# A change to a kernel

A Trainium2 kernel in raw Bass. Each change is traced through the code before it is run; then its result is given, and at the end why.

## The inputs

From the reference program:

~~~python
D_MODEL = 1024
BATCH = 1
SEQ = 1024
DEPTH = 1
GRID_W = 64
CTX_LEN = 256
D_MIX = 1024
D_FOURIER = 256
N_FOURIER_GROUPS = 4
FOURIER_GROUP = D_FOURIER // N_FOURIER_GROUPS
HEAD_DIM = 64
N_NA_HEADS = 12
D_NA = N_NA_HEADS * HEAD_DIM
NA_ROWS_MAX = 8
NA_COLS = 16
ROPE_THETA = 10000.0
N_GROUPS = 4
EXPERTS_PER_GROUP = 8
N_EXPERTS = N_GROUPS * EXPERTS_PER_GROUP
TOP_K = 2
D_EXPERT = 512
MOE_BLOCK = 128
N_MOD = 6
D_IN_PROJ = D_FOURIER + 3 * D_NA
EPS = 1e-6
kernel_name = "hymba_fnet_natten_hmoe_dit"
_drawn_inputs = setup_inputs
def setup_inputs(seed: int = 0) -> dict:
    key = jax.random.key(seed)
    ks = jax.random.split(key, 20)
    f32 = jnp.float32
    nrm = lambda k, shape, s: jax.random.normal(k, shape, f32) * s
    return {
        "x": nrm(ks[0], (BATCH, SEQ, D_MODEL), 1.0),
        "c": nrm(ks[1], (BATCH, D_MODEL), 1.0),
        "ctx": nrm(ks[2], (BATCH, CTX_LEN, D_MODEL), 1.0),
        "c_ctx": nrm(ks[3], (D_MODEL,), 1.0),
        "w_ada": nrm(ks[4], (DEPTH, D_MODEL, N_MOD * D_MODEL), 0.5 * D_MODEL ** -0.5),
        "b_ada": nrm(ks[5], (DEPTH, N_MOD * D_MODEL), 0.02),
        "g_norm1": 1.0 + nrm(ks[6], (DEPTH, D_MODEL), 0.05),
        "w_in": nrm(ks[7], (DEPTH, D_MODEL, D_IN_PROJ), D_MODEL ** -0.5),
        "w_fmix": nrm(ks[8], (DEPTH, D_FOURIER, D_FOURIER), D_FOURIER ** -0.5),
        "rpb": nrm(ks[9], (DEPTH, N_NA_HEADS, 2 * NA_ROWS_MAX - 1, 2 * NA_COLS - 1), 0.2),
        "g_out": 1.0 + nrm(ks[10], (DEPTH, D_MIX), 0.05),
        "w_out": nrm(ks[11], (DEPTH, D_MIX, D_MODEL), D_MIX ** -0.5),
        "g_norm2": 1.0 + nrm(ks[12], (DEPTH, D_MODEL), 0.05),
        "w_router_group": nrm(ks[13], (DEPTH, D_MODEL, N_GROUPS), D_MODEL ** -0.5),
        "w_router_expert": nrm(ks[14], (DEPTH, D_MODEL, N_EXPERTS), D_MODEL ** -0.5),
        "w_gate": nrm(ks[15], (DEPTH, N_EXPERTS, D_MODEL, D_EXPERT), D_MODEL ** -0.5),
        "w_up": nrm(ks[16], (DEPTH, N_EXPERTS, D_MODEL, D_EXPERT), D_MODEL ** -0.5),
        "w_down": nrm(ks[17], (DEPTH, N_EXPERTS, D_EXPERT, D_MODEL), D_EXPERT ** -0.5),
        "g_final": 1.0 + nrm(ks[18], (D_MODEL,), 0.05),
    }
def setup_inputs(seed=0):
    import zlib
    import numpy as np
    out = dict(_drawn_inputs(seed))
    spreads = {}
    factors = {'g_norm1': 3.441, 'rpb': 3.594, 'g_out': 3.268, 'g_norm2': 2.883}
    for name, (base, spread) in spreads.items():
        noise = np.random.default_rng([zlib.crc32(name.encode()), seed]).standard_normal(out[name].shape)
        drawn = base * np.exp(spread * noise) if base else spread * noise
        out[name] = __import__('jax').numpy.asarray(drawn.astype(out[name].dtype))
    for name, factor in factors.items():
        out[name] = (out[name] * factor).astype(out[name].dtype)
    return out
~~~

## The kernel

This version passes the check below. Parts that the changes do not touch are left out, as marked.

~~~python
from contextlib import ExitStack
import numpy as np
import concourse.bass as bass
from concourse import mybir
F32 = mybir.dt.float32
F32R = mybir.dt.float32r
BF16 = mybir.dt.bfloat16
I32 = mybir.dt.int32
ALU = mybir.AluOpType
ACT = mybir.ActivationFunctionType
AX = mybir.AxisListType
P = 128
D = 1024
KD = D // P
N = 1024
NT = N // P
L = 256
# ... lines 18 to 30 left out
LOC = KR * KC
# ... lines 32 to 37 left out
NEG = -1.0e30
LOWEST = -3.0e38
START = 1
CAP = P
OVB = 16
RC = 224
CHUNKS, CHUNK = 6, 2048
RING = 4
SPLITS = 5
LISTED = 27
AWAKE = 32
NORMS = [(0, 2), (2, 2), (4, 3), (7, 1)]
class Counter:
    def __init__(self, engine, sem, base=0):
        self.engine, self.sem, self.base, self.n = engine, sem, base, 0
    def on(self, engine):
        self.engine = engine
        return self
    def step(self, instruction):
        instruction.then_inc(self.sem, 1)
        self.n += 1
        self.engine.wait_ge(self.sem, self.base + self.n)
class Buffers:
    pass
class Arrays:
    def __init__(self, d):
        self.vecs, self.w_ada, self.x_nat, self.x_perm, self.ctx = d["vecs"], d["w_ada"], d["x_nat"], d["x_perm"], d["ctx"]
        self.w_in, self.w_fmix, self.w_out, self.w_router, self.rpb = d["w_in"], d["w_fmix"], d["w_out"], d["w_router"], d["rpb"]
        self.w_gate, self.w_up, self.w_down, self.g_final = d["w_gate"], d["w_up"], d["w_down"], d["g_final"]
        self.ident, self.chan, self.dft, self.rope, self.ropeq, self.rot, self.mask = (
            d["ident"], d["chan"], d["dft"], d["rope"], d["ropeq"], d["rot"], d["mask"])
        self.before, self.route_c = d["before"], d["route_c"]
class Mem:
    def __init__(self, nc, stack):
        self.nc, self.stack = nc, stack
    def sb(self, name, shape, dt=F32):
        return self.stack.enter_context(self.nc.sbuf_tensor(name, shape, dt))
    def ps(self, name, shape, dt=F32):
        return self.stack.enter_context(self.nc.psum_tensor(name, shape, dt))
    def sem(self, name):
        return self.stack.enter_context(self.nc.semaphore(name))
def halves_of(x):
    return x.rearrange("p (c n) -> p c n", c=2)
def first_tiles(nc, m, a, s):
    with ExitStack() as stack:
        t = Mem(nc, stack)
        rows = a.vecs.shape[0]
        vrow = t.sb("vrow", [rows, P])
        junk = t.sb("junk", [P, D])
        flat = t.sb("flat", [P, 512])
        part = t.sb("part", [P, 2, KD])
        p_v, p_c = t.ps("p_v", [P, 512]), t.ps("p_c", [P, 4, P])
        p_r = t.ps("p_r0", [P, 512])
        p_t = [t.ps(f"p_t{b}", [P, 512]) for b in range(4)]
        vecs_in, w_in = t.sem("vecs_in"), [t.sem(f"wa_in{b}") for b in range(4)]
        vecs_t, cond_ok, consts_ok = t.sem("vecs_t"), t.sem("cond_ok"), t.sem("consts_ok")
        multiplied, flat_ok, columns, mods = t.sem("multiplied"), t.sem("flat_ok"), t.sem("columns"), t.sem("mods")
        turned, moved_a, moved_v = t.sem("turned"), t.sem("moved_a"), t.sem("moved_v")
        cond = s.cond[:].rearrange("p (w k) -> p k w", w=2)
        with nc.Block(no_gpsimd_drain=True) as block:
            @block.sync
            def _(sp):
                def latents(g):
                    src = a.x_nat[g * 256:(g + 1) * 256, :]
                    sp.dma_start(s.x1[:, 2 * g:2 * g + 2, :], src.rearrange("(t p) n -> p t n", p=P)).then_inc(s.x_in[g], 16)
                sp.dma_start(vrow[:], a.vecs).then_inc(vecs_in, 16)
                sp.dma_start(s.ident[:], a.ident).then_inc(vecs_in, 16)
                latents(0)
                for k in range(KD):
                    if k >= 4:
                        sp.wait_ge(multiplied, k - 3)
                    sp.dma_start(s.raw[k % 4][:], a.w_ada[k * P:(k + 1) * P, 0:2 * D]).then_inc(w_in[k % 4], 16)
                for h in range(2):
                    c0 = DF + 2 * DN + h * DN // 2
                    sp.dma_start(s.wv[:, :, h * DN // 2:(h + 1) * DN // 2],
                                 a.w_in[:, c0:c0 + DN // 2].rearrange("(k p) n -> p k n", p=P)).then_inc(s.wv_in[h], 16)
                for g in range(1, 4):
                    latents(g)
                sp.dma_start(s.xc[:], a.ctx.rearrange("(t p) n -> p t n", p=P)).then_inc(s.x_in[4], 16)
            @block.gpsimd
# ... lines 118 to 124 stand in the diff
                act.activation(s.cond[:], s.vcol[:, 48:64], ACT.Silu).then_inc(cond_ok, 1)
                act.wait_ge(consts_ok, 3)
                squares(act, s, junk, 0)
                scale_row(act, s, 0)
                for u in range(4):
# ... lines 130 to 137 stand in the diff
                dve.wait_ge(vecs_t, 1)
                dve.tensor_copy(s.vcol[:], p_v[:, 0:rows]).then_inc(cond_ok, 1)
                inverse_roots(dve, c, s, 0)
                scale_row(dve, s, 1)
                for u in range(4):
# ... lines 143 to 159 stand in the diff
                pe.transpose(p_v[:, 0:rows], vrow[:], s.ident[0:rows, 0:rows]).then_inc(vecs_t, 1)
                def modulation(k):
                    pe.wait_ge(w_in[k % 4], 16 * (k // 4 + 1))
                    for g in range(4):
                        last = pe.matmul(p_r[32 * g:32 * g + 2, :], cond[:, k, :], s.raw[k % 4][:, g * 512:(g + 1) * 512],
# ... lines 165 to 170 stand in the diff
                for k in range(KD):
                    if k >= 4:
                        pe.wait_ge(moved_a if k % 2 == 0 else moved_v, k // 2 - 1)
                    for i in range(2):
                        last = pe.transpose(p_t[k % 4][:, i * P:(i + 1) * P], s.x1[:, i, k * P:(k + 1) * P], s.ident[:])
                    last.then_inc(turned, 1)
                for k in range(3, KD):
                    modulation(k)
                pe.wait_ge(flat_ok, 4)
                for q in range(4):
                    last = pe.transpose(p_c[:, q, 0:98], flat[0:98, q * P:(q + 1) * P], s.ident[0:98, 0:98])
                last.then_inc(columns, 1)
def token_tile(s, i):
    return s.x1[:, i, :] if i < NT else s.xc[:, i - NT, :]
def squares(act, s, junk, g):
    act.wait_ge(s.x_in[g], 16)
    for i in (2 * g, 2 * g + 1):
        act.activation(junk[:], token_tile(s, i), ACT.Square, accum_out=s.ss0[:, i:i + 1]).then_inc(s.squared, 1)
        act.wait_ge(s.squared, i + 1)
    pair = slice(2 * g, 2 * g + 2)
    act.activation(s.root0[:, pair], s.ss0[:, pair], ACT.Sqrt, scale=1.0 / D, bias=s.epsb[:, 0:1]).then_inc(s.rooted, 1)
def inverse_roots(dve, c, s, g):
    pair = slice(2 * g, 2 * g + 2)
    dve.wait_ge(s.rooted, g + 1)
    c.step(dve.reciprocal(s.rstd0[:, pair], s.root0[:, pair]))
    newton(dve, c, s.rstd0[:, pair], s.ss0[:, pair], s.tmp0[:, pair], D, n=1)
    dve.sem_inc(s.inverted, 1)
def scale_row(engine, s, i):
    x = token_tile(s, i)
    if i % 2 == 0:
        engine.wait_ge(s.inverted, i // 2 + 1)
        engine.activation(x, x, ACT.Copy, scale=s.rstd0[:, i:i + 1]).then_inc(s.normed, 1)
    else:
        engine.tensor_scalar(x, x, s.rstd0[:, i:i + 1], None, ALU.mult).then_inc(s.normed, 1)
def newton(dve, c, r, ss, tmp, width, n=None):
    rr, tt, sq = (r[:], tmp[:], ss[:]) if n is None else (r, tmp, ss)
    c.step(dve.tensor_tensor(tt, rr, rr, ALU.mult))
    c.step(dve.tensor_scalar(sq, sq, 1.0 / width, EPS, ALU.mult, ALU.add))
    c.step(dve.tensor_tensor(tt, tt, sq, ALU.mult))
    c.step(dve.tensor_scalar(tt, tt, -0.5, 1.5, ALU.mult, ALU.add))
    c.step(dve.tensor_tensor(rr, rr, tt, ALU.mult))
def project_values(nc, m, a, s):
    with ExitStack() as stack:
        t = Mem(nc, stack)
        wv = s.wv
        wf = t.sb("wf", [P, KD, DF])
        junk = t.sb("junk2", [P, D])
        vrow = [t.sb(f"v_row{b}", [P, DN]) for b in range(2)]
        fmix = t.sb("fmix", [P, 2, DF])
        chan = t.sb("chan", [P, 2, P])
        ab = t.sb("ab", [P, 2, 2 * DF])
        gg = s.x1[:, 0:2, :].rearrange("p a (b n) -> p (a b) n", b=2)
        ft = s.x1[:, 4:6, :]
        dft = [s.raw[b][:, 0:NT * P].rearrange("p (n c m) -> p n c m", n=NT // 2, c=2) for b in range(2)]
        half = N // 2
        plus, minus = (s.raw[2][:, w * N:(w + 1) * N].rearrange("p (c n) -> p c n", c=2) for w in range(2))
        middle = s.raw[1][:, NT * P:(NT + 2) * P].rearrange("p (c n) -> p c n", c=2)
        wa = [t.sb(f"wa2{b}", [P, 2, D]) for b in range(2)]
        acc = [t.sb(f"acc2{b}", [P, D]) for b in range(2)]
        tmp = t.sb("tmp2", [P, KD])
        p_v = [t.ps(f"p_v{b}", [P, 2, 512]) for b in range(2)]
        p_f = [t.ps(f"p_f{b}", [P, 512]) for b in range(2)]
        p_m = t.ps("p_m", [P, 512])
        wv_in = s.wv_in
        turned, mod_a, mod_v = t.sem("turned2"), t.sem("mod_a"), t.sem("mod_v")
        wf_in, fm_in = t.sem("wf_in"), t.sem("fm_in")
        wa_in = [t.sem(f"wa2_in{b}") for b in range(2)]
        dft_in = [t.sem(f"dft_in{b}") for b in range(2)]
        v_out = [t.sem(f"v_out{b}") for b in range(2)]
        values, values_moved = t.sem("values"), t.sem("values_moved")
        four, four_moved = t.sem("four"), t.sem("four_moved")
        accs, modsum, modmoved = t.sem("accs2"), t.sem("modsum"), t.sem("modmoved")
        folded = t.sem("folded")
        AB, FT, G = 2, 6, 10
        with nc.Block(no_gpsimd_drain=True) as block:
            @block.sync
            def _(sp):
                sp.dma_start(wf[:], a.w_in[:, 0:DF].rearrange("(k p) n -> p k n", p=P)).then_inc(wf_in, 16)
                sp.dma_start(fmix[:], a.w_fmix.rearrange("(k p) n -> p k n", p=P)).then_inc(fm_in, 16)
                sp.dma_start(chan[:], a.chan.rearrange("c p n -> p c n")).then_inc(fm_in, 16)
                for b in range(2):
                    sp.dma_start(dft[b][:], a.dft[b].rearrange("(n p) c m -> p n c m", p=P)).then_inc(dft_in[b], 16)
                for w in range(2):
                    pair_weights(sp, a, s, 0, w)
                for u in range(16):
                    j, k = 2 + u // 4, 2 * (u % 4)
                    if u >= 2:
                        sp.wait_ge(accs, 2 * (u - 1))
                    src = a.w_ada[k * P:(k + 2) * P, j * D:(j + 1) * D]
                    sp.dma_start(wa[u % 2][:], src.rearrange("(k p) n -> p k n", p=P)).then_inc(wa_in[u % 2], 16)
                for i in range(2, NT):
                    sp.wait_ge(four, G + i - 1)
# ... lines 263 to 273 left out
                    pool.memset(minus[:, c, 0:1], 0.0).then_inc(folded, 1)
                    pool.tensor_copy(middle[:, c, 0:1], ft[:, c, half:half + 1]).then_inc(folded, 1)
            @block.scalar
            def _(act):
                def fourier(u):
                    act.wait_ge(four, u + 1)
                    src = p_f[u % 2]
                    if u < AB:
                        act.activation(ab[:, u, :], src[:], ACT.Copy).then_inc(four_moved, 1)
                    elif u < FT:
                        c_, h = (u - 2) // 2, (u - 2) % 2
                        act.activation(ft[:, c_, h * 512:(h + 1) * 512], src[:], ACT.Copy).then_inc(four_moved, 1)
                    elif u < G:
                        act.activation(gg[:, u - FT, :], src[:], ACT.Copy).then_inc(four_moved, 1)
                    else:
                        act.activation(s.fout[:, u - G, :], src[:, 0:DF], ACT.Copy).then_inc(four_moved, 1)
                def modulate(g, k, src):
                    sh, sc = (0, 1) if g < 4 else (2, 3)
                    act.activation(s.ht[:, k, g * 256:(g + 1) * 256], src, ACT.Identity,
                                   scale=s.cols[:, sc, k:k + 1], bias=s.cols[:, sh, k:k + 1]).then_inc(mod_a, 1)
                def tokens(g):
                    squares(act, s, junk, g)
                    scale_row(act, s, 2 * g)
                    for r in range(2):
                        act.wait_ge(turned, 4 * (g - 1) + 2 * r + 1)
                        for e in range(2):
                            modulate(g, 4 * r + e, p_f[0][:, e * 256:(e + 1) * 256])
                for k in (0, 1, 4, 5):
                    modulate(0, k, s.ht[:, k, 0:256])
                for i in range(NT + 2):
                    if i < 4:
                        tokens(i + 1)
                    act.wait_ge(values, i + 1)
                    if i >= 2 and i < NT:
                        act.wait_ge(v_out[i % 2], 16 * (i // 2))
                    dst = vrow[i % 2][:] if i < NT else s.vctx[:, i - NT, :]
                    act.activation(dst.rearrange("p (c n) -> p c n", c=2), p_v[i % 2][:, :, 0:DN // 2], ACT.Copy).then_inc(values_moved, 1)
                    if i < NT:
                        act.wait_ge(values_moved, i + 1)
                        act.dma_start(a.v_rows[i * P:(i + 1) * P, :], vrow[i % 2][:]).then_inc(v_out[i % 2], 16)
                for u in range(G + NT):
                    fourier(u)
                for b in range(2):
                    act.wait_ge(v_out[b], 16 * (NT // 2))
            @block.vector
            def _(dve):
                c = s.chain.on(dve)
                n = 0
                def modulation(u):
                    nonlocal n
                    j = u // 4
                    dve.wait_ge(wa_in[u % 2], 16 * (u // 2 + 1))
                    for k in (2 * (u % 4), 2 * (u % 4) + 1):
                        dst, cc = acc[j % 2], s.cond[:, k:k + 1]
                        if k == 0:
                            if j >= 2:
                                dve.wait_ge(modsum, j - 1)
                            dve.tensor_scalar(dst[:], wa[u % 2][:, k % 2, :], cc, None, ALU.mult).then_inc(accs, 1)
                        else:
                            dve.wait_ge(accs, n)
                            dve.scalar_tensor_tensor(dst[:], wa[u % 2][:, k % 2, :], cc, dst[:], ALU.mult, ALU.add).then_inc(accs, 1)
                        n += 1
                def modulation_out(j):
                    dve.wait_ge(modsum, j + 1)
                    if j == 2:
                        c.step(dve.tensor_tensor(tmp[:], p_m[:, 0:KD], s.vcol[:, 32:40], ALU.add))
                        dve.scalar_tensor_tensor(s.scale2[:], tmp[:], 1.0, s.vcol[:, 72:80], ALU.add, ALU.mult).then_inc(modmoved, 1)
                    else:
                        dst = {0: s.gate1, 1: s.shift2, 3: s.gate2}[j]
                        dve.tensor_tensor(dst[:], p_m[:, 0:KD], s.vcol[:, 8 * (2 + j):8 * (3 + j)], ALU.add).then_inc(modmoved, 1)
                def modulate(g, k, src):
                    sh, sc = (0, 1) if g < 4 else (2, 3)
                    dve.tensor_scalar(s.ht[:, k, g * 256:(g + 1) * 256], src, s.cols[:, sc, k:k + 1], s.cols[:, sh, k:k + 1],
                                      ALU.mult, ALU.add).then_inc(mod_v, 1)
                def tokens(g):
                    inverse_roots(dve, c, s, g)
                    scale_row(dve, s, 2 * g + 1)
                    for r in range(2):
                        dve.wait_ge(turned, 4 * (g - 1) + 2 * r + 2)
                        for e in range(2):
# ... lines 354 to 362 stand in the diff
                modulation_out(3)
            @block.tensor
            def _(pe):
                def turn(g):
                    pe.wait_ge(s.normed, 2 * g + 2)
                    for r in range(2):
                        for b in range(2):
                            pe.wait_ge((mod_a, mod_v)[b], 4 * g + 2 * r)
                            for e in range(2):
                                k = 4 * r + 2 * b + e
                                for i in range(2):
                                    last = pe.transpose(p_f[b][:, e * 256 + i * P:e * 256 + (i + 1) * P],
# ... lines 375 to 381 stand in the diff
                        pe.wait_ge(values_moved, i - 1)
                    for h in range(2):
# ... lines 384 to 389 stand in the diff
                def modulation_sum(j):
                    pe.wait_ge(accs, 8 * (j + 1))
                    if j >= 1:
                        pe.wait_ge(modmoved, j)
                    src = acc[j % 2]
                    for k in range(KD):
                        last = pe.matmul(p_m[:, k:k + 1], src[:, k * P:(k + 1) * P], s.ones[:, 0:1], start=True, stop=True)
                    last.then_inc(modsum, 1)
                def fourier(u):
                    if u >= 2:
                        pe.wait_ge(four_moved, u - 1)
                    dst = p_f[u % 2]
                    if u < AB:
                        for c in range(2):
                            last = pe.matmul(dst[:, c * DF:(c + 1) * DF], chan[:, c, :], fmix[:, u, :], start=True, stop=True)
                    elif u < FT:
                        c, h = (u - 2) // 2, (u - 2) % 2
                        for k in range(KD):
                            last = pe.matmul(dst[:], wf[:, k, c * P:(c + 1) * P], s.ht[:, k, h * 512:(h + 1) * 512],
                                             start=(k == 0), stop=(k == KD - 1))
                    elif u < G:
                        i = u - FT
                        pe.wait_ge(folded, 11)
                        rows = slice(i * P, (i + 1) * P)
                        for c in range(2):
                            pe.matmul(dst[:, 0:DF], plus[:, c, rows], ab[:, c, 0:DF], start=(c == 0), stop=(c == 1))
                        for c in range(2):
                            last = pe.matmul(dst[:, DF:], minus[:, c, rows], ab[:, c, DF:], start=(c == 0), stop=(c == 1 and i > 0))
                        if i == 0:
                            for c in range(2):
                                last = pe.matmul(dst[:, DF:], middle[:, c, :], ab[:, c, 0:DF], start=False, stop=(c == 1))
                    else:
                        i = u - G
                        pe.wait_ge(four_moved, G)
                        pe.wait_ge(dft_in[i % 2], 16 * (i // 2 + 1))
                        for n in range(NT // 2):
                            for c in range(2):
                                last = pe.matmul(dst[:, 0:DF], dft[i % 2][:, n, c, :], gg[:, n, c * DF:(c + 1) * DF],
                                                 start=(n + c == 0), stop=(n == NT // 2 - 1 and c == 1))
                    last.then_inc(four, 1)
                for i in range(NT + 2):
                    value_tile(i)
                    if i < 4:
                        turn(i + 1)
                pe.wait_ge(fm_in, 32)
                pe.wait_ge(wf_in, 16)
                fourier(0)
                fourier(1)
                modulation_sum(0)
                for u in range(2, 6):
                    if u == 4:
                        modulation_sum(1)
                    fourier(u)
                modulation_sum(2)
                modulation_sum(3)
                for u in range(FT, G + NT):
                    fourier(u)
def pair_weights(sp, a, s, hp, w):
    src = a.w_in[:, DF + w * DN + hp * P:DF + w * DN + (hp + 1) * P]
    sp.dma_start(s.wqk[:, :, w, :], src.rearrange("(k p) n -> p k n", p=P)).then_inc(s.wqk_in[w], 16)
def attention(nc, m, a, s):
    TILES = [(half, j) for j in range(4) for half in range(2)]
    STEPS = HP * NT
    with ExitStack() as stack:
        t = Mem(nc, stack)
        rope, ropeq = s.x1[:, 0:2, :], s.x1[:, 2:4, :]
        qp, qr = [s.x1[:, 4 + b, :] for b in range(2)], [s.x1[:, 6 + b, :] for b in range(2)]
        kr = [s.raw[0][:, b * N:(b + 1) * N] for b in range(2)]
        kc = [s.raw[1][:, b * L:(b + 1) * L] for b in range(2)]
        plain, spart, square = (s.raw[1][:, g * 512:(g + 1) * 512] for g in range(1, 4))
        vh = s.raw[2][:].rearrange("p (g n) -> p g n", g=16)
        wqk, w_in = s.wqk, s.wqk_in
        wo = s.arena[:, 0:KD * D].rearrange("p (k n) -> p k n", k=KD)
        rot = t.sb("rot", [P, P])
        mask = t.sb("mask", [P, 6, LOC], BF16)
        table = t.sb("table", [P, NT, 2 * LOC + L])
        prob = [t.sb(f"prob{b}", [P, 2, KEYS]) for b in range(2)]
        probt = [t.sb(f"probt{b}", [P, 2 * KEYS + P]) for b in range(2)]
        top = [t.sb(f"top{b}", [P, 2]) for b in range(2)]
        rsum = [t.sb(f"rsum{b}", [P, 2]) for b in range(2)]
# ... lines 470 to 491 left out
        with nc.Block() as block:
# ... lines 493 to 535 left out
            def _(pool):
# ... lines 537 to 540 left out
                def add_mask(hp, g):
                    pool.wait_ge(tab_in[g], 128 * (hp + 1))
                    for h in range(2):
                        c0 = h * (LOC + L)
                        part = table[:, 4 * g:4 * g + 4, c0:c0 + LOC]
                        pool.tensor_tensor(part, part, mask[:, 2 * g:2 * g + 4, :], ALU.add).then_inc(masked, 1)
                def add_squares(hp, g):
# ... lines 548 to 551 left out
                    part = s.acc[:].rearrange("p (h n) -> p h n", h=2)[:, :, 2 * g * P:2 * (g + 1) * P]
                    pool.tensor_tensor(part, part, square.rearrange("p (h n) -> p h n", h=2), ALU.add).then_inc(summed, 1)
# ... lines 554 to 565 left out
            def _(act):
                def take(hp, g):
# ... lines 568 to 572 left out
                    if g < 2:
                        grid = src[:].rearrange("p (r j c) -> p j r c", r=QR, j=4)[:, :, ::-1, ::-1]
                        tile = qp[b][:, g * 512:(g + 1) * 512].rearrange("p (j r c) -> p j r c", r=QR, j=4)
                        act.activation(tile, grid, ACT.Copy, scale=HD ** -0.5).then_inc(proj_moved, 1)
                    elif g < 4:
                        act.wait_ge(roped, 4 * hp + (3 if g == 3 else 0))
                        act.activation(plain, src[:], ACT.Copy).then_inc(proj_moved, 1)
                    else:
                        act.activation(kc[b], src[:, 0:L], ACT.Copy).then_inc(proj_moved, 1)
# ... lines 582 to 584 left out
                def move_turned(n):
# ... lines 586 to 588 left out
                    act.activation(probt[n % 2][:, 0:512], p_t[:, 0:512], ACT.Copy).then_inc(pt_act, 1)
                def gain(hp, g):
                    u = 2 * hp + g
                    part = nat_part(hp, g)
# ... lines 593 to 595 left out
                    act.activation(square.rearrange("p (h n) -> p h n", h=2), part, ACT.Square).then_inc(squared, 1)
                    act.wait_ge(squared, NT + 2 * u + 1)
                    act.activation(part, part, ACT.Copy, scale=s.vcol[:, 82 + hp:83 + hp]).then_inc(squared, 1)
# ... lines 599 to 619 left out
            def _(dve):
# ... lines 621 to 660 left out
                def invert(n):
                    dve.wait_ge(exped, 2 * n + 2)
                    c.step(dve.reciprocal(rinv[n % 2][:], rsum[n % 2][:]))
                    dve.tensor_copy(spread[n % 2][:].rearrange("p (h d) -> p h d", h=2),
                                    rinv[n % 2][:].unsqueeze(2).to_broadcast([P, 2, HD])).then_inc(inverted, 1)
# ... lines 666 to 698 left out
            def _(pe):
                def project(hp, g, part=None):
                    w = 0 if g < 2 else 1
                    dst = p_o if hp == 0 and g % 2 == 1 else p_j
                    if g in (0, 2) and part in (None, 0):
# ... lines 704 to 706 left out
                    elif hp >= 1 and part == 0:
                        pe.wait_ge(proj_moved, 5 * hp)
                        pe.wait_ge(spun, 4 * hp + g)
                    cols = slice((g % 2) * 512, (g % 2 + 1) * 512) if g < 4 else slice(N, N + L)
                    ks = range(KD) if part is None or g == 4 else range(4 * part, 4 * part + 4)
                    for k in ks:
                        last = pe.matmul(dst[:, 0:cols.stop - cols.start], wqk[:, k, w, :], s.ht[:, k, cols],
# ... lines 714 to 803 left out
def mix_and_route(nc, m, a, s):
    RUNS = 5
    with ExitStack() as stack:
# ... lines 807 to 815 left out
        before, ones_b = t.sb("before", [P, P], BF16), t.sb("ones_b", [P, P], BF16)
# ... lines 817 to 828 left out
        p_l, p_r = t.ps("p_l", [P, 512]), t.ps("p_r", [P, 512])
# ... lines 830 to 841 left out
        both = t.sb("both", [P, NT + 1, NE], BF16)
# ... lines 843 to 848 left out
        with nc.Block(no_gpsimd_drain=True) as block:
# ... lines 850 to 868 left out
            def _(pool):
# ... lines 870 to 872 left out
                c.step(pool.memset(both[:, NT:NT + 1, :], 0.0))
                pool.wait_ge(c_in, 48)
                c.step(pool.tensor_tensor(wrs[:], wr[:], s.scale2[:].unsqueeze(2).to_broadcast([P, KD, NG + NE]), ALU.mult))
                pool.wait_ge(chosen, 1)
                for d in range(2):
                    pool.tensor_tensor(code[:, :, d, :], one_e.rearrange("p (k e) -> p k e", e=NE),
                                       digits[:, 2 * NT * d:2 * NT * (d + 1)].unsqueeze(2).to_broadcast([P, 2 * NT, NE]), ALU.mult).then_inc(coded, 1)
# ... lines 880 to 886 left out
            def _(act):
                def move(run):
                    act.wait_ge(turned, 2 * run + 1)
                    if run in rows:
                        act.activation(rows[run][:, 0:512], p_t[0][:], ACT.Copy).then_inc(t_act, 1)
                    else:
                        g = half_of[run]
                        act.activation(ft[:, 0, g * 512:(g + 1) * 512], p_t[0][:], ACT.Copy, scale=s.vcol[:, 80:81]).then_inc(t_act, 1)
# ... lines 895 to 903 left out
                def move_x(n):
# ... lines 905 to 907 left out
                    act.activation(xt[n % 2][:, 0:4, :], p_t[0][:].rearrange("p (k q) -> p k q", k=4), ACT.Copy).then_inc(t_act, 1)
# ... lines 909 to 941 left out
            def _(dve):
# ... lines 943 to 945 left out
                def norm_groups():
                    dve.wait_ge(sums_ok, 1)
                    ts(ss[:, 1, :], p_r[:, 0:NT], 1.0 / DN, None, ALU.mult).then_inc(sums_ok, 1)
# ... lines 949 to 955 left out
                def move(run):
# ... lines 957 to 959 left out
                    else:
                        g = half_of[run]
                        ts(ft[:, 1, g * 512:(g + 1) * 512], p_t[1][:], s.vcol[:, 81:82], None, ALU.mult).then_inc(t_dve, 1)
# ... lines 963 to 1013 left out
                step(tt(lg[:], p_l[:, 0:NT * (NG + NE)].rearrange("p (i n) -> p i n", i=NT),
                        rstd[:, 2, :].unsqueeze(2).to_broadcast([P, NT, NG + NE]), ALU.mult))
                step(tt(lg[:], lg[:], p_l[:, NT * (NG + NE):(NT + 1) * (NG + NE)].unsqueeze(1).to_broadcast([P, NT, NG + NE]), ALU.add))
                def bc(x, n):
                    return x.unsqueeze(2).to_broadcast([P, NT, n])
# ... lines 1019 to 1029 left out
                step(tt(lpart[:], lge, goh[:].unsqueeze(2).to_broadcast([P, NT, EPG, NG]), ALU.mult))
# ... lines 1031 to 1037 left out
                for k in range(2):
                    step(tt(halves[:, k].rearrange("p (i g e) -> p i g e", i=NT, g=NG), goh[:].unsqueeze(3).to_broadcast([P, NT, NG, EPG]),
                            eoh[:, k].unsqueeze(2).to_broadcast([P, NT, NG, EPG]), ALU.mult))
                tt(both[:, 0:NT, :].rearrange("p i e -> p (i e)"), halves[:, 0], halves[:, 1], ALU.add).then_inc(chosen, 1)
# ... lines 1042 to 1046 left out
                step(tt(pick[:].rearrange("p (k i) e -> p k (i e)", k=2), halves, p_r[:, 0:NT * NE].unsqueeze(1).to_broadcast([P, 2, NT * NE]), ALU.mult))
# ... lines 1048 to 1058 left out
                step(dve.tensor_copy(total, p_r[:, NT * NE:(NT + 1) * NE]))
            @block.tensor
            def _(pe):
                def spread(run, cols):
                    pe.wait_ge(t_act, run)
                    pe.wait_ge(t_dve, run)
                    for b in range(2):
                        for k in range(4):
                            last = pe.transpose(p_t[b][:, k * P:(k + 1) * P], cols[:, 4 * b + k:4 * b + k + 1].to_broadcast([P, P]), s.ident[:])
# ... lines 1068 to 1106 left out
                def route_shift():
                    pe.wait_ge(pool_ok, 4)
                    for k in range(KD):
                        last = pe.matmul(p_l[:, NT * 36:(NT + 1) * 36], s.shift2[:, k:k + 1].to_broadcast([P, P]), wr[:, k, :],
                                         start=(k == 0), stop=(k == KD - 1))
                    last.then_inc(logits, 1)
                for n in range(NT):
                    last = pe.matmul(p_r[:, n:n + 1], s.acc[:, n * P:(n + 1) * P], s.ones[:, 0:1], start=True, stop=True)
# ... lines 1115 to 1145 left out
                flat = both[:].rearrange("p i e -> p (i e)")
                pe.matmul(p_r[:, 0:(NT + 1) * NE], before[:], flat, start=True, stop=False)
                for d in range(1, NT + 1):
                    last = pe.matmul(p_r[:, d * NE:(NT + 1) * NE], ones_b[:], flat[:, 0:(NT + 1 - d) * NE], start=False, stop=(d == NT))
# ... lines 1150 to 1168 left out
class ExpertTiles:
    def __init__(self, t, s):
# ... lines 1171 to 1180 left out
        self.tokens, self.rows = t.sb("tokens", [CAP, 1], I32), t.sb("rows", [CAP, 1], I32)
# ... lines 1182 to 1186 left out
class OverTables:
# ... lines 1188 to 1222 left out
    def owners(self, pool, c, s):
        tt, ts, now, other = pool.tensor_tensor, pool.tensor_scalar, self.upto, self.spent
        ends = self.wide[0:1, 0:OVB * NE].rearrange("p (b e) -> p b e", b=OVB)
        c.step(tt(ends, now[0:1, :].unsqueeze(1).to_broadcast([1, OVB, NE]), self.iota[0:1, 0:OVB].unsqueeze(2).to_broadcast([1, OVB, NE]), ALU.subtract))
# ... lines 1227 to 1231 left out
    def starts(self, pool, c):
        U, tt = 2 * NT, pool.tensor_tensor
        pick = self.wide[:, 0:U * NE].rearrange("p (u e) -> p u e", u=U)
        c.step(tt(pick, self.one_e.rearrange("p (u e) -> p u e", u=U), self.first.unsqueeze(1).to_broadcast([P, U, NE]), ALU.mult))
# ... lines 1236 to 1241 left out
    def blocks(self, pool, c):
# ... lines 1243 to 1248 left out
        c.step(tt(hit, self.start.unsqueeze(2).to_broadcast([P, U, OVB]), self.iota[:, 0:OVB].unsqueeze(1).to_broadcast([P, U, OVB]), ALU.subtract))
        c.step(ts(hit, hit, 0.0, None, ALU.is_equal))
        for d in range(2):
            c.step(tt(self.code[:, :, d, :], hit, self.digits[:, U * d:U * (d + 1)].unsqueeze(2).to_broadcast([P, U, OVB]), ALU.mult))
# ... lines 1253 to 1289 left out
def main_experts(nc, t, a, s, x, q):
# ... lines 1291 to 1296 left out
    with nc.Block(no_gpsimd_drain=True) as block:
# ... lines 1298 to 1341 left out
        def _(act):
            def split(n, j):
                i = place[n, j]
                act.wait_ge(loaded[j], 16 * (n + 1))
                if i >= SPLITS:
                    act.wait_ge(used, i - SPLITS + 1)
                act.activation(x.high[i % SPLITS][:], x.raw[j][:, :], ACT.Copy).then_inc(high_ok, 1)
            def x_split(n):
# ... lines 1350 to 1352 left out
                act.activation(x.x_high[:], x.p_x[:], ACT.Copy).then_inc(x_high, 1)
            def h_split(n):
# ... lines 1355 to 1357 left out
                act.activation(x.h_high[:], x.p_h[:], ACT.Copy).then_inc(h_high, 1)
            def move_y(n):
# ... lines 1360 to 1362 left out
                act.activation(x.y[n % 2].rearrange("p (c n) -> p c n", c=2), x.p_y[:], ACT.Copy).then_inc(y_ok, 1)
            split(0, 0)
            x_split(0)
            split(0, 1)
            split(0, 2)
            for n in range(NE):
                if n >= 1:
                    h_split(n - 1)
                split(n, 3)
                if n >= 1:
                    split(n - 1, 4)
# ... lines 1374 to 1377 left out
                if n >= 1:
                    split(n - 1, 5)
                if n >= 2:
                    move_y(n - 2)
                if n + 1 < NE:
                    split(n + 1, 0)
                    x_split(n + 1)
                    split(n + 1, 1)
                    split(n + 1, 2)
            split(NE - 1, 4)
            h_split(NE - 1)
            split(NE - 1, 5)
# ... lines 1390 to 1392 left out
        def _(dve):
            c = s.chain.on(dve)
            def split(n, j):
                i = place[n, j]
                dve.wait_ge(high_ok, i + 1)
                dve.tensor_tensor(x.low[i % SPLITS][:], x.raw[j][:, :], x.high[i % SPLITS][:], ALU.subtract).then_inc(low_ok, 1)
# ... lines 1399 to 1404 left out
            split(0, 0)
            x_split(0)
            split(0, 1)
            split(0, 2)
            for n in range(NE):
                if n >= 1:
                    h_split(n - 1)
                split(n, 3)
                if n >= 1:
                    split(n - 1, 4)
                    split(n - 1, 5)
                if n + 1 < NE:
                    split(n + 1, 0)
# ... lines 1418 to 1425 left out
                if n + 1 < NE:
                    x_split(n + 1)
                    split(n + 1, 1)
                    split(n + 1, 2)
            split(NE - 1, 4)
            h_split(NE - 1)
            split(NE - 1, 5)
# ... lines 1433 to 1495 left out
def spare_blocks(nc, t, a, s, x, q):
# ... lines 1497 to 1502 left out
    with nc.Block() as block:
# ... lines 1504 to 1513 left out
        def _(pool):
# ... lines 1515 to 1518 left out
            def body(n):
                pick(n, x.tokens, x.over_token, 1)
                pool.indirect_dma_start(x.xg[0], None, a.h_rows, bass.IndirectOffsetOnAxis(ap=x.tokens[:], axis=0),
# ... lines 1522 to 1531 left out
        def _(act):
            def body(n):
                act.wait_ge(q.x_turned, n + NE + 1)
                act.activation(x.x_whole, x.p_x[:], ACT.Copy).then_inc(q.x_high, 1)
# ... lines 1536 to 1538 left out
                act.activation(x.h_whole[:], x.p_h[:], ACT.Copy).then_inc(q.h_high, 1)
# ... lines 1540 to 1579 left out
def finish(nc, a, s):
    with ExitStack() as stack:
# ... lines 1582 to 1594 left out
        with nc.Block() as block:
            @block.sync
            def _(sp):
# ... lines 1598 to 1600 left out
                sp.dma_start(gains[:], a.g_final.to_broadcast([P, D])).then_inc(g_in, 16)
# ... lines 1602 to 1609 left out
            def _(pe):
                for k in range(KD):
                    last = pe.transpose(p_g[:, k // 4, (k % 4) * P:(k % 4 + 1) * P], s.gate2[:, k:k + 1].to_broadcast([P, P]), s.ident[:])
# ... lines 1613 to 1625 left out
            def _(act):
                act.wait_ge(spread, 1)
                act.activation(halves(gate2[:]), p_g[:], ACT.Copy).then_inc(spread_ok, 1)
# ... lines 1629 to 1637 left out
            def _(dve):
# ... lines 1639 to 1654 left out
                def scale(g):
                    t0, n = NORMS[g]
                    part = slice(t0, t0 + n)
                    dve.wait_ge(rooted, t0 + n + g + 1)
                    c.step(dve.reciprocal(rstd[:, part], root[:, part]))
                    newton(dve, c, rstd[:, part], ss[:, part], tmp[:, part], D, n=1)
# ... lines 1661 to 1679 left out
def build(nc, arrays, out):
# ... lines 1681 to 1685 left out
    with ExitStack() as stack:
# ... lines 1687 to 1690 left out
        s.vcol = m.sb("vcol", [P, a.vecs.shape[0]])
# ... lines 1692 to 1705 left out
        part = lambda first, n: s.arena[:, first * 512:(first + n) * 512]
        s.xg, s.late_raw = [part(0, 2), part(2, 2)], [part(4, 4), part(8, 4)]
        s.y5, s.silu5, s.h5, s.keep = [part(12, 2), part(14, 2)], part(16, 1), part(17, 1), part(18, 2)
        s.wqk, s.wqk_in = s.raw[3][:].rearrange("p (k w n) -> p k w n", k=KD, w=2), [m.sem(f"wqk_in{w}") for w in range(2)]
        with ExitStack() as mixer:
# ... lines 1711 to 1713 left out
            with ExitStack() as begin:
                b = Mem(nc, begin)
                s.wv, s.xc = b.sb("wv", [P, KD, DN]), b.sb("xc", [P, 2, D])
                s.cols, s.epsb = b.sb("cols", [P, 4, KD]), b.sb("epsb", [P, 1])
# ... lines 1718 to 1812 left out
~~~

## The check

Each version is built for the chip and then run in the instruction-level simulator with its race detector on. The run must end, and the outputs must be finite and agree with the reference within bounds. A version can fail by a data race, a semaphore race, a deadlock, NaN or inf, wrong values, a read of memory that it has not written, or a refusal by the build. The simulator fills memory that was never written with NaN and refuses most reads of bytes that still belong to an earlier tile. The race detector takes semaphore waits and drains, with what follows from them, as order. Queue order serves between TensorE's matmuls and transposes, except in the row-tile case below; on another engine it does not order a compute instruction's write after an earlier compute instruction's read, whatever the distance. It also counts as data races, when nothing orders them, two engines on one PSUM bank and 32-partition quadrant, reads included; two matmuls from different row tiles of one tiling mode into one bank and quadrant; and two Pool instructions in which different Q7 cores both read or both write the same 16 partitions, the cores being counted from each operand's start partition. A wait on an engine's compute instruction covers its earlier compute instructions. Most reads of SBUF or PSUM bytes last written under another tensor's name are refused, padding included.

## Change 1, to the kernel above

~~~diff
--- before.py
+++ after.py
@@ -118,7 +118,7 @@
             def _(pool):
                 pool.memset(s.ones[:], 1.0).then_inc(consts_ok, 1)
                 pool.memset(s.epsb[:], EPS).then_inc(consts_ok, 1)
-                pool.memset(flat[:], 0.0).then_inc(consts_ok, 1)
+                pool.memset(p_r[:], 0.0).then_inc(consts_ok, 1)
             @block.scalar
             def _(act):
                 act.wait_ge(cond_ok, 1)
@@ -130,8 +130,7 @@
                     act.wait_ge(turned, 2 * u + 1)
                     act.activation(s.ht[:, 2 * u, 0:256], p_t[2 * u % 4][:, 0:256], ACT.Copy).then_inc(moved_a, 1)
                 act.wait_ge(multiplied, KD)
-                for g in (0, 1):
-                    act.activation(flat[32 * g:32 * g + 2, :], p_r[32 * g:32 * g + 2, :], ACT.Copy).then_inc(flat_ok, 1)
+                act.activation(flat[0:98, 0:256], p_r[0:98, 0:256], ACT.Copy).then_inc(flat_ok, 1)
             @block.vector
             def _(dve):
                 c = s.chain.on(dve)
@@ -143,17 +142,16 @@
                     dve.wait_ge(turned, 2 * u + 2)
                     dve.tensor_copy(s.ht[:, 2 * u + 1, 0:256], p_t[(2 * u + 1) % 4][:, 0:256]).then_inc(moved_v, 1)
                 dve.wait_ge(multiplied, KD)
-                dve.wait_ge(consts_ok, 3)
-                for g in (2, 3):
-                    dve.tensor_copy(flat[32 * g:32 * g + 2, :], p_r[32 * g:32 * g + 2, :]).then_inc(flat_ok, 1)
+                dve.tensor_copy(flat[0:98, 256:512], p_r[0:98, 256:512]).then_inc(flat_ok, 1)
                 dve.wait_ge(columns, 1)
-                def found(w, j):
-                    return p_c[:, :, 64 * j + w:64 * j + w + 33:32].rearrange("p q h -> p h q")
-                split = lambda x: x.rearrange("p (h q) -> p h q", h=2)
-                for w in range(2):
-                    c.step(dve.tensor_tensor(split(s.cols[:, 2 * w, :]), found(w, 0), split(s.vcol[:, 0:8]), ALU.add))
-                    c.step(dve.tensor_tensor(split(part[:, w, :]), found(w, 1), split(s.vcol[:, 8:16]), ALU.add))
-                    c.step(dve.scalar_tensor_tensor(s.cols[:, 2 * w + 1, :], part[:, w, :], 1.0, s.vcol[:, 64:72], ALU.add, ALU.mult))
+                def found(j):
+                    return p_c[:, :, 64 * j:64 * j + 64].rearrange("p q (h w) -> p w h q", w=32)[:, 0:2]
+                def both(x):
+                    return x.unsqueeze(1).to_broadcast([P, 2, KD])
+                split = lambda x: x.rearrange("p w (h q) -> p w h q", h=2)
+                c.step(dve.tensor_tensor(split(s.cols[:, 0:4:2, :]), found(0), split(both(s.vcol[:, 0:8])), ALU.add))
+                c.step(dve.tensor_tensor(split(part[:]), found(1), split(both(s.vcol[:, 8:16])), ALU.add))
+                c.step(dve.scalar_tensor_tensor(s.cols[:, 1:4:2, :], part[:], 1.0, both(s.vcol[:, 64:72]), ALU.add, ALU.mult))
             @block.tensor
             def _(pe):
                 pe.wait_ge(vecs_in, 32)
@@ -165,6 +163,7 @@
                                          start=(k == 0), stop=(k == KD - 1))
                     last.then_inc(multiplied, 1)
                 pe.wait_ge(cond_ok, 2)
+                pe.wait_ge(consts_ok, 3)
                 for k in range(3):
                     modulation(k)
                 pe.wait_ge(s.normed, 2)
@@ -354,9 +353,11 @@
                             modulate(g, 4 * r + 2 + e, p_f[1][:, e * 256:(e + 1) * 256])
                 for k in (2, 3, 6, 7):
                     modulate(0, k, s.ht[:, k, 0:256])
+                tokens(1)
+                tokens(2)
                 for u in range(16):
-                    if u % 2 == 0 and u < 8:
-                        tokens(u // 2 + 1)
+                    if u in (2, 4):
+                        tokens(u // 2 + 2)
                     modulation(u)
                     if u % 4 == 3 and u >= 7:
                         modulation_out(u // 4 - 1)
@@ -375,7 +376,7 @@
                                                         token_tile(s, 2 * g + i)[:, k * P:(k + 1) * P], s.ident[:])
                             last.then_inc(turned, 1)
                 def value_tile(i):
-                    if i % 2 == 0:
+                    if i % 2 == 0 and i > 0:
                         pe.wait_ge(mod_a, 2 * i + 4)
                         pe.wait_ge(mod_v, 2 * i + 4)
                     if i >= 2:
@@ -384,6 +385,8 @@
                         if i == 0:
                             pe.wait_ge(wv_in[h], 16)
                         for k in range(KD):
+                            if i == 0 and h == 0:
+                                pe.wait_ge((mod_a, mod_v)[k // 2 % 2], 2 * (k // 4) + k % 2 + 1)
                             last = pe.matmul(p_v[i % 2][:, h, 0:DN // 2], s.ht[:, k, i * P:(i + 1) * P],
                                              wv[:, k, h * 384:(h + 1) * 384], start=(k == 0), stop=(k == KD - 1))
                     last.then_inc(values, 1)
~~~

### Trace

Step 1, hunks in order.
- H1: Pool's third constant moves from `flat` (SBUF) to `p_r` (PSUM, "p_r0", [128, 512] F32, one bank); `consts_ok` still gains 1.
- H2: ScalarE replaces two copies of 2-partition strips by one copy of `[0:98, 0:256]`; `flat_ok` changes from two increments to one.
- H3: VectorE drops its `consts_ok` wait and copies `[0:98, 256:512]` once, `flat_ok` from two to one; `found` and the column adds are merged over w.
- H4: TensorE gains `pe.wait_ge(consts_ok, 3)`.
- H5: VectorE calls tokens(1) and tokens(2) before the modulation loop, tokens(3) and (4) at u = 2 and 4.
- H6, H7: `value_tile(0)` waits on `mod_a`/`mod_v` per k instead of once.

Step 2, H1. The line is `pool.memset(p_r[:], 0.0).then_inc(consts_ok, 1)`, inside the function under `@block.gpsimd`. The tensor comes from `p_r = t.ps("p_r0", [P, 512])`, and `Mem.ps` calls `nc.psum_tensor`. Is a Pool write to PSUM legal? The Trainium skill, on the PSUM page, says that GpSimd has neither read nor write access to PSUM and that an operation of that engine with a PSUM operand is refused by the verifier. No `nc.any` dispatch stands between; the engine is named outright. This operand is therefore illegal on its engine and memory, on every schedule, before anything executes.

Step 3, the purpose of H1. The matmuls write only partitions 32g to 32g+1 of `p_r`, so the memset supplies the other rows that the 98-row copies now read. If it were accepted, rows 2..31 and so on would be zero: `first_mm` clears bits and not data. `flat[0:98]` is then wholly written by the two column halves, and rows 98..127 are unread, since the transposes take `flat[0:98, ...]`. Removing the memset of `flat` leaves no hole by itself. The only writer of the spare `p_r` rows is the refused instruction.

Step 4, H2 and H3 counts. `flat_ok` after the change: ScalarE one copy, +1; VectorE one copy, +1; total 2. Before: 2 + 2 = 4. The consumer, after the modulation loop on TensorE, is `pe.wait_ge(flat_ok, 4)`. Does any hunk touch that line? H4 covers the lines around `pe.wait_ge(cond_ok, 2)`, ending at `pe.wait_ge(s.normed, 2)`; the wait comes later, in the printed text outside every hunk. It remains 4. No other printed line increments `flat_ok`, and it is local to `first_tiles`. TensorE would wait for ever at 2, VectorE would stop at `dve.wait_ge(columns, 1)`, and the run would hang. This is a second fault, certain if execution were reached.

Step 5, H2 against H3, bank access. ScalarE waits `multiplied >= 8` and reads `p_r[0:98, 0:256]`. VectorE waits `multiplied >= 8` and reads `p_r[0:98, 256:512]`. The tensor is 512 × 4 = 2048 bytes per partition, one bank, so both halves share it, in quadrants 0 to 3. Previously ScalarE took quadrants 0 and 1 and VectorE 2 and 3. Does anything order the two reads now? Neither engine waits on the other's `flat_ok` between. By the stated check, reads in one bank and quadrant count as a race. A third fault, also only in an execution.

Step 6, H4 and the dropped wait. `consts_ok` reaches 3 from Pool's three memsets, and TensorE waits for 3 before its first write of `p_r`. VectorE's removed `consts_ok` wait guarded the zeroing of `flat`, which is gone; its reading of `p_r` follows `multiplied`, which follows that TensorE wait. ScalarE still waits for 3 before using `s.epsb`. Order here is sound.

Step 7, the new `found`. `p_c[:, :, 64j:64j+64]` split as (h, w=32), then w 0..1: column 64j + 32h + w. For j = 1, h = 1, w = 1 it is 97, the last transposed column. The old slice started at 64j + w with step 32, giving the same columns. Destination `s.cols[:, 0:4:2, :]` is rows 0 and 2; the last operation fills rows 1 and 3 from `part`. With h = 2, q = 4, the vector index is 4h + q, matching `split`. Each operation has one PSUM tensor at most. The indices hold.

Step 8, H5. tokens(1) needs `turned` 1 to 4, posted by `turn(1)` after value_tile(0); tokens(2) needs `turn(2)`, after value_tile(1). Can moving it earlier form a cycle? value_tile(0) needs four modulations per engine, which precede tokens on both. ScalarE does tokens(1), then takes values(0), then tokens(2); value_tile(1) has no `values_moved` wait. `turn(2)` needs `mod_v >= 8`, which tokens(1) supplies. tokens(3) at u = 2 and tokens(4) at u = 4 keep the groups in order, indices 2//2+2 = 3 and 4//2+2 = 4. SyncE's waits on `accs` only delay weight loads. No cycle appears.

Step 9, H6 and H7. For k = 0, 1, 4, 5 the choice `k // 2 % 2` gives `mod_a` with thresholds 1, 2, 3, 4; for 2, 3, 6, 7 it gives `mod_v` with 1, 2, 3, 4. The initial loops `(0, 1, 4, 5)` and `(2, 3, 6, 7)` issue in exactly that order. By the end of h = 0 both have reached 4, so h = 1 and value_tile(1), which reads columns 128..255 of the same tiles, are covered. value_tile(2) still waits for 8. This closes.

Step 10, weighing. Three faults stand: the Pool write to PSUM, met when the kernel is built; the ScalarE/VectorE reads of one bank; and the wait for 4 where 2 arrive. The first needs no execution and holds on every schedule. If a builder let it through, the race and then the hang would remain. The forecast is a refusal of the build over `pool.memset(p_r[:], 0.0)`.

Verdict before the run: the build refuses it (chance of passing: 2 in 100).

### Result

The version was refused by the build.

~~~text
ValueError: I-77 (InstMemset): outs[0], tensor 'p_r0', is in PSUM, which the Pool engine (nc.gpsimd) cannot read or write, and the compiler refuses it. Issue this instruction on nc.vector or nc.scalar, or give it a tensor in SBUF
  line 1813, in kernel: build(nc, aps, out)
  line 1724, in build: first_tiles(nc, mm, a, s)
  line 117, in first_tiles: @block.gpsimd
  line 121, in _: pool.memset(p_r[:], 0.0).then_inc(consts_ok, 1)
~~~

## Trying a fix

Step 2 found it: I-77, the InstMemset on `p_r0` at line 121, is Pool's. Steps 4 and 5 found the faults behind it. VectorE must zero `p_r`; copies split at partition 64 keep quadrants apart without an extra wait; TensorE must await 2.

~~~diff
--- before.py
+++ after.py
@@ -119,5 +119,4 @@
                 pool.memset(s.ones[:], 1.0).then_inc(consts_ok, 1)
                 pool.memset(s.epsb[:], EPS).then_inc(consts_ok, 1)
-                pool.memset(p_r[:], 0.0).then_inc(consts_ok, 1)
             @block.scalar
             def _(act):
@@ -131,8 +130,9 @@
                     act.activation(s.ht[:, 2 * u, 0:256], p_t[2 * u % 4][:, 0:256], ACT.Copy).then_inc(moved_a, 1)
                 act.wait_ge(multiplied, KD)
-                act.activation(flat[0:98, 0:256], p_r[0:98, 0:256], ACT.Copy).then_inc(flat_ok, 1)
+                act.activation(flat[0:64, :], p_r[0:64, :], ACT.Copy).then_inc(flat_ok, 1)
             @block.vector
             def _(dve):
                 c = s.chain.on(dve)
+                dve.memset(p_r[:], 0.0).then_inc(consts_ok, 1)
                 dve.wait_ge(vecs_t, 1)
                 dve.tensor_copy(s.vcol[:], p_v[:, 0:rows]).then_inc(cond_ok, 1)
@@ -143,5 +143,5 @@
                     dve.tensor_copy(s.ht[:, 2 * u + 1, 0:256], p_t[(2 * u + 1) % 4][:, 0:256]).then_inc(moved_v, 1)
                 dve.wait_ge(multiplied, KD)
-                dve.tensor_copy(flat[0:98, 256:512], p_r[0:98, 256:512]).then_inc(flat_ok, 1)
+                dve.tensor_copy(flat[64:98, :], p_r[64:98, :]).then_inc(flat_ok, 1)
                 dve.wait_ge(columns, 1)
                 def found(j):
@@ -176,5 +176,5 @@
                 for k in range(3, KD):
                     modulation(k)
-                pe.wait_ge(flat_ok, 4)
+                pe.wait_ge(flat_ok, 2)
                 for q in range(4):
                     last = pe.transpose(p_c[:, q, 0:98], flat[0:98, q * P:(q + 1) * P], s.ident[0:98, 0:98])
~~~

Pool posts two and VectorE one to `consts_ok`, so the waits for 3 cover every constant, and the memset waits on nothing, so no cycle arises. ScalarE reads quadrants 0 and 1, VectorE quadrants 2 and 3; together they write `flat[0:98]` and post the 2 that TensorE awaits. The remaining risk is the merged four-dimensional column adds and the earlier `tokens` calls, never yet run. Both traced sound, so a pass is likely. Chance of passing: 87 in 100.

The patched version passed the check.

The run confirms that the build accepts the version and that the check finds no race or hang in it; the patched version was not run on a chip. The patch cures the fault and gives up only the column split of the copies. "VectorE must zero `p_r`" is too strong: the message offers "nc.vector or nc.scalar". The merged column adds, the moved `tokens` calls and the per-k waits passed together; no run tested one alone.

## Why change 1 failed

The rule is the Trainium skill's, on its PSUM page: GpSimd neither reads nor writes PSUM. The old operand, `flat`, comes from `t.sb`, so the same Pool call was legal there. VectorE may write PSUM with 4-byte elements.

Two more rules decide the faults that the refusal hid, neither of which was run by itself. A wait for at least a count needs increments that add up to at least that count. Two engines on one PSUM bank and quadrant need an order, another bank or, as before the change, separate quadrants.

On a chip. The build refuses this version, so no program exists and nothing reaches a chip.

The trace in hindsight. The forecast was right. Step 2 decided it, from the operand's space and the engine named in the call; steps 4 and 5 also hold.

Recounted: `flat_ok` receives 1 + 1 = 2 against a wait for 4; `p_r` is 512 × 4 = 2048 bytes per partition, one bank, with rows 0 to 97 reaching into all four quadrants; the last column read is 64 + 32 + 1 = 97.

The first result settles only the refusal. The hang and the bank race were not run. The patched version has neither: it waits for 2, and ScalarE takes rows 0 to 63, VectorE 64 to 97. It keeps the new `found`, the moved `tokens` calls and the per-k waits, so its pass supports steps 7 to 9.

To carry over. When a memset or copy is redirected to another tensor, check whether that tensor comes from `sbuf_tensor` or `psum_tensor` and whether the issuing engine can access it: GpSimd has no PSUM access. When copies that signal a semaphore are merged, recount every wait on it and the bank and quadrants each engine now reads.
